# A change to a kernel

A Trainium2 kernel in raw Bass. Each change is traced through the code before it is run; then its result is given, and at the end why.

## The inputs

From the reference program:

~~~python
D_MODEL = 1024
BATCH = 1
SEQ = 256
DEPTH = 2
HEAD_DIM = 64
N_Q_HEADS = 8
N_KV_HEADS = 2
GQA_GROUP = N_Q_HEADS // N_KV_HEADS
WINDOW = 128
ROPE_THETA = 10000.0
RET_HEADS = 4
RET_QK_DIM = 128
RET_V_DIM = 2 * RET_QK_DIM
RET_CHUNK = 128
RET_THETA = 10000.0
D_FF = 4 * D_MODEL
EPS = 1e-6
ATT_Q = N_Q_HEADS * HEAD_DIM
ATT_KV = N_KV_HEADS * HEAD_DIM
RET_QK = RET_HEADS * RET_QK_DIM
RET_V = RET_HEADS * RET_V_DIM
SPLIT_SIZES = (ATT_Q, ATT_KV, ATT_KV, RET_QK, RET_QK, RET_V, RET_V, D_MODEL, D_MODEL)
W_IN = sum(SPLIT_SIZES)
SPLIT_POINTS = tuple(int(v) for v in np.cumsum(SPLIT_SIZES)[:-1])
ATT_WIDTH = D_MODEL // 2
HEAD_DIM_2 = 128
ATT_HEADS = ATT_WIDTH // HEAD_DIM_2
ROT_DIM = HEAD_DIM_2 // 4
ROPE_THETA_2 = 500000.0
MOBA_BLOCK = 256
MOBA_TOPK = 3
Q_CHUNK = 128
POOL_WIDTH = D_MODEL // 2
POOL_WINDOWS = (2, 4, 8, 16)
POOL_GROUPS = len(POOL_WINDOWS)
POOL_GROUP_W = POOL_WIDTH // POOL_GROUPS
EVEN_IN = 4 * ATT_WIDTH + 2 * POOL_WIDTH
S5_STATE = 64
def setup_inputs(seed=0):
    out = dict(first_inputs(seed))
    for name, value in second_inputs(seed + 1).items():
        if name != "x":
            out[name + "_2"] = value
    return out
def setup_inputs(seed=0):
    import zlib
    import numpy as np
    out = dict(_drawn_inputs(seed))
    spreads = {}
    factors = {'o_lam_re_2': 8.0,
     'o_b_re_2': 2.979,
     'o_b_im_2': 3.315,
     'o_c_re_2': 2.919,
     'o_c_im_2': 3.127,
     'o_glu_b_2': 8.0,
     'o_ln_b_2': 8.0}
    for name, (base, spread) in spreads.items():
        noise = np.random.default_rng([zlib.crc32(name.encode()), seed]).standard_normal(out[name].shape)
        drawn = base * np.exp(spread * noise) if base else spread * noise
        out[name] = jnp.asarray(drawn.astype(out[name].dtype))
    for name, factor in factors.items():
        out[name] = (out[name] * factor).astype(out[name].dtype)
    return out
~~~

## The kernel

This version passes the check below. Parts that the changes do not touch are left out, as marked.

~~~python
from contextlib import ExitStack
import concourse.bass as bass
import numpy as np
from concourse import mybir
F32 = mybir.dt.float32
F32R = mybir.dt.float32r
ALU = mybir.AluOpType
ACT = mybir.ActivationFunctionType
AX_X = mybir.AxisListType.X
P = 128
D = 1024
SEQ = 256
# ... lines 13 to 25 left out
RET_QK = 128
# ... lines 27 to 37 left out
CONV_K = 31
HALF = 4
TAPS = 4
TAP_ROWS = 32
TAP_GROUPS = -(-CONV_K // TAPS)
CONV_SPAN = (TAP_GROUPS - 1) * TAPS + SEQ
# ... lines 44 to 107 left out
def shape_constants():
# ... lines 109 to 116 left out
    tabs["att_cos"], tabs["att_sin"] = by_tile(np.cos(ang)), by_tile(np.sin(ang))
    theta = (f(1.0) / (f(10000.0) ** np.linspace(0.0, 1.0, RET_QK // 2, dtype=f))).astype(f)
    ang = pos[:, None] * np.repeat(theta, 2)[None]
    tabs["ret_cos"], tabs["ret_sin"] = by_tile(np.cos(ang)), by_tile(np.sin(ang))
# ... lines 121 to 127 left out
    before = np.where(part[None, :] > part[:, None], 0.0, NEG)
# ... lines 129 to 132 left out
    tabs["att2_cos"], tabs["att2_sin"] = by_tile(np.cos(ang)), by_tile(np.sin(ang))
# ... lines 134 to 146 left out
def build_program(nc, ins, consts, where, out):
    ctx = ExitStack()
    with ctx:
# ... lines 150 to 187 left out
        arena = sb("arena", [P, STACK_AT + 4 * HALF * CONV_SPAN])
        vec = sb("vec", [P, V_COLS])
        conv_w = sb("conv_w", [P, TAP_GROUPS * channels])
# ... lines 191 to 328 left out
        s5_x = [[area(11264 + 2048 * b + 1024 * i, HALF, SEQ) for i in range(2)] for b in range(2)]
        s5_o = [h[:, i, :].rearrange("p (q t) -> p q t", q=HALF) for i in range(2)]
# ... lines 331 to 341 left out
        bank = ctx.enter_context(nc.psum_tensor("bank", [P, 8, 512], F32))
# ... lines 343 to 373 left out
        lo_ready = sem("lo_ready")
# ... lines 375 to 486 left out
        last_sines = sem("last_sines")
        last_turned = sem("last_turned")
# ... lines 489 to 494 left out
        states_ready = sem("states_ready")
        y_done = sem("y_done")
# ... lines 497 to 552 left out
        def rotate_pairs(eng, o, l, t, tmp):
# ... lines 554 to 559 left out
            sin = tab("ret_sin")[:, t * RET_QK:(t + 1) * RET_QK].rearrange("p (d e) -> p d e", e=2)[:, :, 0]
            sin = sin.unsqueeze(1).broadcast_to([P, heads, RET_QK // 2])
# ... lines 562 to 565 left out
            o.mark(eng.tensor_tensor(bp[:, :, :, 0], zp[:, :, :, 1], sin, ALU.mult))
            o.mark(eng.tensor_tensor(bp[:, :, :, 1], zp[:, :, :, 0], sin, ALU.mult))
# ... lines 568 to 571 left out
            eng.tensor_tensor(to[:, :, :, :, 1], a5[:, :, :, :, 1], b5[:, :, :, :, 1], ALU.add).then_inc(rot_done[t], 1)
            eng.wait_ge(rot_done[t], l + 1)
        def rotate_halves(eng, o, l, t, tmp):
# ... lines 575 to 580 left out
            sin = tab("att_sin")[:, t * half:(t + 1) * half].unsqueeze(1).broadcast_to([P, heads, half])
# ... lines 582 to 586 left out
            o.mark(eng.tensor_tensor(b4[:, :, 0, :], z[:, :, 1, :], sin, ALU.mult))
            o.mark(eng.tensor_tensor(b4[:, :, 1, :], z[:, :, 0, :], sin, ALU.mult))
# ... lines 589 to 591 left out
            for e, op in ((0, ALU.subtract), (1, ALU.add)):
# ... lines 593 to 601 left out
        def _(sp):
# ... lines 603 to 776 left out
            for c in range(2):
                for half in range(2):
                    load(square_piece(ins["o_w_out_2"][0], c, half))
                if c == 0:
                    sp.wait_ge(states_ready, HALF)
# ... lines 782 to 792 left out
        def _(pe):
# ... lines 794 to 1008 left out
            def turn_rows(src, ready, need, groups=((0,), (1,), (2, 3)), tiles=range(T)):
                for banks in groups:
# ... lines 1011 to 1293 left out
                        mlp_last(l)
                    else:
                        mlp_down(l, f)
                    if f + 2 < F_GROUPS:
                        mlp_up(l, f + 2)
            mixer_first(0, E_USE, E_PIECE)
            for g in range(1, 3):
                tokens_out(E_USE + g, E_PIECE + 2 * g, 2, hT_hi, hT_lo)
            pool_features(E_USE + 3, E_PIECE + 6)
            pe.wait_ge(q2T_ready, 1)
            pe.wait_ge(k2T_ready, 1)
            for hd in range(ATT2_HEADS):
                pe.matmul(TURN[hd][:, 0:P], q2T[:, hd, 0:P], k2T[:, hd, 0:P], start=True, stop=True)
                last = pe.matmul(TURN[hd][:, P:3 * P], q2T[:, hd, P:SEQ], k2T[:, hd, :], start=True, stop=True)
                last.then_inc(scores2_done, 1)
            features_out(E_USE + 4, E_PIECE + 8, 2, hT_hi, hT_lo)
            def pool_products():
                pe.wait_ge(pool_mean, 1)
                pe.wait_ge(poolw_landed, 16)
                for j in range(HALF):
                    last = pe.matmul(bank[:, (2, 5)[j // 2], (j % 2) * SEQ:(j % 2 + 1) * SEQ], pool_w[:, j, :], pool_m[:, j, :],
                                     start=True, stop=True)
                    if j % 2:
                        last.then_inc(pool_done, 1)
            def values2():
                pe.wait_ge(probs2T_ready, 2)
                for hd in range(ATT2_HEADS):
                    dst = TURN[hd // 2][:, (hd % 2) * SEQ:(hd % 2 + 1) * SEQ]
                    v_at = slice(hd * P, (hd + 1) * P)
                    pe.matmul(dst[:, 0:P], zv[:, 0, v_at], probs2T[:, hd, 0:P], start=True, stop=True)
                    pe.matmul(dst[:, P:SEQ], zv[:, 0, v_at], probs2T[:, hd, P:2 * P], start=True, stop=False)
                    last = pe.matmul(dst[:, P:SEQ], zv[:, 1, v_at], probs2T[:, hd, 2 * P:3 * P], start=False, stop=True)
                    if hd % 2:
                        last.then_inc(pv2_done, 1)
            features_out(E_USE + 5, E_PIECE + 10, 2, hT_hi, hT_lo, after={(0, 1): pool_products, (1, 2): values2})
            tokens_out(E_OUT_USE, E_OUT_PIECE, 2, uT_hi, uT_lo, halves=(1, 0), rows_ready=(2, 4))
            for t in range(T):
                out_ready(E_OUT_USE + 1, t)
                for i in range(2):
                    p = E_OUT_PIECE + 2 + i
                    piece_ready(p)
                    s = p % SPLIT_RING
                    k0, at = (1 - i) * KP, slice(t * P, (t + 1) * P)
                    parts = [(OUT[t], uT_hi[:, k0 + kk, at], uT_lo[:, k0 + kk, at], w_hi[:, s, kk, :], w_lo[:, s, kk, :], False)
                             for kk in range(KP)]
                    last = products(parts, i == 0, i == 1)
                    if t:
                        last.then_inc(piece_used, 1)
                if t == 0:
                    last.then_inc(out0_done, 1)
            odd_first(O_USE + SU, O_PIECE + 2 * SU)
            def turn_su():
                pe.wait_ge(s5_mats, 5)
                for b in range(2):
                    for j in (2 * b, 2 * b + 1):
                        for t in range(T):
                            if b == 0 and j == 0:
                                pe.wait_ge(out_free[t], O_USE + SU + 1)
                            c = (j % 2) * SEQ + t * P
                            last = pe.transpose(SU_T[b][:, c:c + P], su_rows[:, t, j * P:(j + 1) * P], ident)
                    last.then_inc(su_turned, 1)
            def drive(j):
                if j:
                    pe.wait_ge(drive_read, j)
                if j % 2 == 0:
                    pe.wait_ge(su_ready, j // 2 + 1)
                for b in range(2):
                    for q in range(4):
                        rows_q = slice(32 * q, 32 * q + 32)
                        last = pe.matmul(bank[:, 4 + q, b * SEQ:(b + 1) * SEQ], b_mat[rows_q, b, j, :], su[rows_q, j, :],
                                         start=True, stop=True)
                last.then_inc(drive_done, 1)
            def outputs(j):
                pe.wait_ge(states_ready, j + 1)
                if j == HALF - 1:
# ... lines 1369 to 1375 stand in the diff
                    for q in range(4):
                        last = pe.matmul(bank[32 * q:32 * q + 32, 2, 0:SEQ], c_mat[:, m, j, 32 * q:32 * q + 32], states[:, q, :],
                                         start=(i == 0), stop=(i == len(parts) - 1))
                last.then_inc(y_done, 1)
            def convolve(j, groups=range(TAP_GROUPS)):
                if j == 0 and groups[0] == 0:
                    pe.wait_ge(stack_landed, 16 * 4 * TAPS)
                    pe.wait_ge(taps_ready, 4)
                if j % 2 == 0 and groups[0] == 0:
                    pe.wait_ge(out_free[j // 2], O_USE + GD + 1)
                for a in groups:
                    for q in range(4):
                        last = pe.matmul(OUT[j // 2][32 * q:32 * q + 32, (j % 2) * SEQ:(j % 2 + 1) * SEQ], taps(a, 4 * j + q),
                                         conv_stack[:, j, q, TAPS * a:TAPS * a + SEQ], start=(a == 0), stop=(a == TAP_GROUPS - 1),
                                         skip_group_check=True)
                if j % 2:
                    last.then_inc(conv_done, 1)
            def block_out(p, blocks, banks, in_hi, in_lo, first, rows_ready):
                s = p % SPLIT_RING
                for kk in blocks:
                    rows_ready(kk)
                    for j in range(HALF):
                        at = slice(j * P, (j + 1) * P)
                        dst = banks[j // 2][:, (j % 2) * SEQ:(j % 2 + 1) * SEQ]
                        last = products([(dst, w_hi[:, s, kk, at], w_lo[:, s, kk, at], in_hi[:, kk, :], in_lo[:, kk, :], True)],
                                        first and kk == blocks[0] and j % 2 == 0, kk == KP - 1, shared=True)
                        if j == 1 and kk == KP - 1:
                            last.then_inc(out0_done, 1)
                if blocks[-1] == KP - 1:
                    last.then_inc(piece_used, 1)
            features_out(O_USE + CA, O_PIECE + 2 * CA, 2, hT_hi, hT_lo,
                         after={(0, 0): turn_su, (0, 2): lambda: drive(0)})
            features_out(O_USE + CB, O_PIECE + 2 * CB, 2, hT_hi, hT_lo,
                         after={(0, 0): lambda: drive(1)})
            features_out(O_USE + GC, O_PIECE + 2 * GC, 2, hT_hi, hT_lo,
                         after={(0, 0): lambda: drive(2), (0, 1): lambda: outputs(0)})
            features_out(O_USE + GD, O_PIECE + 2 * GD, 2, hT_hi, hT_lo,
# ... lines 1413 to 1422 stand in the diff
            piece_ready(GLU_PIECE)
            block_out(GLU_PIECE, (0,), GLU_BANKS, y_hi, uT_hi, True, y_rows)
            pe.wait_ge(conv_taken, 2)
            for t in range(T):
                for j in range(HALF):
                    last = pe.transpose(bank[:, 4 + t, j * P:(j + 1) * P], conv_out[:, j, t * P:(t + 1) * P], ident)
                last.then_inc(conv_turned, 1)
            block_out(GLU_PIECE, (1, 2), GLU_BANKS, y_hi, uT_hi, False, y_rows)
            piece_ready(GLU_PIECE + 1)
            block_out(GLU_PIECE + 1, (0,), OUT, y_hi, uT_hi, True, y_rows)
            outputs(3)
            block_out(GLU_PIECE + 1, (1,), OUT, y_hi, uT_hi, False, y_rows)
            pe.wait_ge(ln_done, T)
            for j in range(HALF):
                for t in range(T):
                    c = (j % 2) * SEQ + t * P
                    last = pe.transpose(bank[:, 4 + j // 2, c:c + P], conv_tok[:, t, j * P:(j + 1) * P], ident)
                if j % 2:
                    last.then_inc(ln_turned, 1)
            block_out(GLU_PIECE + 1, (2,), OUT, y_hi, uT_hi, False, y_rows)
            block_out(GLU_PIECE, (3,), GLU_BANKS, y_hi, uT_hi, False, y_rows)
            block_out(GLU_PIECE + 1, (3,), OUT, y_hi, uT_hi, False, y_rows)
            piece_ready(PW_PIECE)
            block_out(PW_PIECE, range(KP), PW_BANKS, hT_hi[:, HALF:KD, :], hT_lo[:, HALF:KD, :], True,
                      lambda kk: pe.wait_ge(cat_lo, 4 + kk // 2 + 1))
            def glu_read():
                for t in range(T):
                    pe.wait_ge(out_free[t], GLU_USE + 2)
            for c in range(2):
                tokens_out(O_OUT_USE + c, O_OUT_PIECE + 2 * c, 2, uT_hi, uT_lo, rows_ready=(4 + 2 + 2, 4 + 2 + 4),
                           banks_free=glu_read if c == 0 else None)
        @block.scalar
        def _(act):
            order = Order(act, act_order)
            copy = ACT.Copy
            def split(p):
                if p >= ALL_PIECES:
                    return
                n = AKV_WIDTH if p < DEPTH * PIECES and p % PIECES in (2 * AKV, 2 * AKV + 1) else COLS
                act.wait_ge(raw_landed[RAW_SLOTS[p]], 16 * raw_uses(p))
                if p >= SPLIT_RING:
                    act.wait_ge(piece_used, p - SPLIT_RING + 1)
                act.activation(w_hi[:, p % SPLIT_RING, :, 0:n], raw_at(p)[:, :, 0:n], copy).then_inc(hi_ready, 1)
            def step(p):
                split(p + AHEAD)
            def evacuate(n, dst, func=copy, scale=None, between=None, banks=OUT):
                for t in range(2):
                    if t and between is not None:
                        between()
                    whole(act, n, t)
                    d = dst(t)
                    act.activation(d, banks[t][:, 0:int(np.prod(d.shape[1:]))] if len(d.shape) == 2 else
                                   banks[t].rearrange("p (a b) -> p a b", b=d.shape[2]),
                                   func, scale=1.0 if scale is None else scale(t)).then_inc(out_free[t], 1)
            def squares(n, t, c):
                act.activation(h[:, t, c * COLS:(c + 1) * COLS], x[:, t, c * COLS:(c + 1) * COLS], ACT.Square, scale=D ** -0.5,
                               accum_out=ssq[:, n, t, c:c + 1]).then_inc(sq_done[t], 1)
            def turn_hi(ph, gain=None, scale=1.0, banks=range(4)):
                for i in banks:
                    act.wait_ge(turned, 4 * (ph - 1) + i + 1)
                    if gain is None:
                        last = act.activation(hT_hi[:, 2 * i:2 * i + 2, :], ROWS_T[i].rearrange("p (k t) -> p k t", k=2), copy, scale=scale)
                    else:
                        for k in (2 * i, 2 * i + 1):
                            last = act.activation(hT_hi[:, k, :], ROWS_T[i][:, (k % 2) * SEQ:(k % 2 + 1) * SEQ], copy,
                                                  scale=vec[:, gain + k:gain + k + 1])
                    last.then_inc(turned_hi, 1)
            def tile_hi(m, t):
                for i in range(2):
                    act.wait_ge(turned, tile_turns(m, t, i) - 4)
                    act.activation(hT_hi[:, KP * i:KP * i + KP, t * P:(t + 1) * P], TILE_T[t][i].rearrange("p (k t) -> p k t", k=KP), copy)\
                       .then_inc(turned_hi, 1)
            def first_rows(k):
                return act.activation(hT_hi[:, k, :], xT(k), copy, scale=first_gain[:, k:k + 1])
            act.wait_ge(first_landed, 16)
            act.activation(w_hi[:, 0, 0, :], first_w(0), copy).then_inc(first_hi, 1)
# ... lines 1499 to 1809 left out
        def _(dve):
# ... lines 1811 to 1821 left out
            def row_mean(n, t):
                dve.wait_ge(sq_done[t], 2 * n + 2)
                dve.scalar_tensor_tensor(out=mean[:, n, t:t + 1], in0=ssq[:, n, t, 0:1], scalar=EPS, in1=ssq[:, n, t, 1:2],
                                         op0=ALU.add, op1=ALU.add).then_inc(mean_ready, 1)
# ... lines 1826 to 1894 left out
            def softmax(l, i, between=lambda: None):
# ... lines 1896 to 1899 left out
                for e in range(2):
                    ins_ = dve.scalar_tensor_tensor(out=probs[:, e, :], in0=bank[:, SCORE_BANKS[i][e], 0:384], scalar=float(HEAD) ** -0.5,
                                                    in1=tab("window"), op0=ALU.mult, op1=ALU.add)
# ... lines 1903 to 1915 left out
                order.link(dve.tensor_tensor(den_all[:, :, :], den[:, :, :], sink_exp[:, :, :], ALU.add))
# ... lines 1917 to 1930 left out
            def retention_mean(l, t):
                dve.wait_ge(ret_sq, 2 * l + t + 1)
                dve.tensor_scalar(ret_ms[:, t, :], ret_ss[:, t, :], 4.0 / RET_V, 4.0 * EPS, ALU.mult, ALU.add).then_inc(ret_mean, 1)
# ... lines 1934 to 1995 left out
            def gated(c, z, n, t):
                whole(dve, n, t)
                at = slice(c * COLS, (c + 1) * COLS)
                dve.scalar_tensor_tensor(out=z[:, t, at], in0=z[:, t, at], scalar=1.0, in1=OUT[t],
                                         op0=ALU.add, op1=ALU.mult).then_inc(out_free[t], 1)
            def mlp_square(l, f):
                n = l * USES + USE_UP + f
                for b in range(2):
# ... lines 2004 to 2007 left out
                    dve.tensor_tensor(halves, UP_PAIR[b][:, :, 0:SEQ], halves, ALU.add).then_inc(out_free[b], 1)
# ... lines 2009 to 2015 left out
            def state_angles(part):
# ... lines 2017 to 2019 left out
                sin, cos, tmp = (v[:, at, :].rearrange("p s t -> p (s t)") for v in (s5_sin, s5_cos, s5_tmp))
                order.settle()
                if stage == 0:
# ... lines 2023 to 2027 left out
                    order.mark(dve.tensor_scalar(tmp, sin, ROUND, -ROUND, ALU.add, ALU.add))
                elif stage == 1:
                    order.mark(dve.tensor_tensor(sin, sin, tmp, ALU.subtract))
                elif stage == 2:
                    for i in tiles:
                        order.mark(dve.scalar_tensor_tensor(out=s5_sin[:, i, :], in0=tab("time"), scalar=s5_small[:, 4, i:i + 1],
                                                            in1=s5_sin[:, i, :], op0=ALU.mult, op1=ALU.add))
                elif stage == 3:
                    order.link(dve.tensor_scalar(tmp, sin, ROUND, -ROUND, ALU.add, ALU.add))
                    order.mark(dve.tensor_tensor(sin, sin, tmp, ALU.subtract))
                else:
                    order.link(dve.tensor_scalar(tmp, sin, 0.25, None, ALU.is_gt))
                    dve.scalar_tensor_tensor(out=cos, in0=sin, scalar=0.25, in1=tmp, op0=ALU.add, op1=ALU.subtract)\
# ... lines 2041 to 2043 left out
            def final_means(t):
                dve.wait_ge(sq_done[t], 2 * (fin + 1) + 2)
                first, second = mean[:, fin, t:t + 1], mean[:, fin + 1, t:t + 1]
                order.mark(dve.tensor_tensor(second, ssq[:, fin + 1, t, 0:1], ssq[:, fin + 1, t, 1:2], ALU.add))
                order.link(dve.scalar_tensor_tensor(out=first, in0=ssq[:, fin, t, 0:1], scalar=EPS, in1=ssq[:, fin, t, 1:2],
                                                    op0=ALU.add, op1=ALU.add))
                dve.scalar_tensor_tensor(out=second, in0=first, scalar=EPS, in1=second, op0=ALU.mult, op1=ALU.add)\
# ... lines 2051 to 2059 left out
            def add_mlp(l, t, c):
                at = slice(c * COLS, (c + 1) * COLS)
                return dve.scalar_tensor_tensor(out=x[:, t, at], in0=ACC[t][c], scalar=rstd2[:, l, t:t + 1], in1=x[:, t, at],
                                                op0=ALU.mult, op1=ALU.add)
            for l in range(DEPTH):
# ... lines 2065 to 2076 left out
                for g in range(W_IN_GROUPS):
# ... lines 2078 to 2104 left out
                    if g in (RG0, RG1):
                        for t in range(T):
                            dve.wait_ge(tanh_ready, 4 * l + 2 * (g - RG0) + t + 1)
                            dve.scalar_tensor_tensor(out=z_rg[:, t, (g - RG0) * COLS:(g - RG0 + 1) * COLS], in0=rg_tanh[:, t, :],
                                                     scalar=1.0, in1=OUT[t], op0=ALU.add, op1=ALU.mult).then_inc(out_free[t], 1)
# ... lines 2110 to 2115 left out
                def mixed(c):
                    n = l * USES + USE_YA[c]
                    at = slice(c * COLS, (c + 1) * COLS)
                    for t in range(T):
# ... lines 2120 to 2125 left out
                        dve.tensor_tensor(*parts, ALU.add).then_inc(m_ready, 1)
# ... lines 2127 to 2151 left out
                for c in range(2):
                    step(p + PIECE_O + 2 * c)
                    step(p + PIECE_O + 2 * c + 1)
                    for t in range(T):
                        whole(dve, l * USES + USE_O + c, t)
                        at = slice(c * COLS, (c + 1) * COLS)
                        dve.tensor_tensor(x[:, t, at], OUT[t], x[:, t, at], ALU.add).then_inc(out_free[t], 1)
# ... lines 2159 to 2218 left out
            def rotate_second(g, t):
# ... lines 2220 to 2224 left out
                sin = tab("att2_sin")[:, t * half:(t + 1) * half].unsqueeze(1).broadcast_to([P, ATT2_HEADS, half])
                r = [rot2_tmp[:, i, :].rearrange("p (h d) -> p h d", h=ATT2_HEADS) for i in range(4)]
                order.mark(dve.tensor_tensor(r[0], z1, cos, ALU.mult))
                order.mark(dve.tensor_tensor(r[1], z2, sin, ALU.mult))
                order.mark(dve.tensor_tensor(r[2], z2, cos, ALU.mult))
                order.mark(dve.tensor_tensor(r[3], z1, sin, ALU.mult))
                order.settle()
                order.mark(dve.tensor_tensor(z1, r[0], r[1], ALU.subtract))
                dve.tensor_tensor(z2, r[2], r[3], ALU.add).then_inc(rope2_done, 1)
# ... lines 2234 to 2251 left out
            for i, (a, b, banks) in enumerate(POOL_OUT):
                dve.wait_ge(pool_upper, i + 1)
                rows = pool_in[:, a:b, POOL_PAD:PW]
                last = dve.tensor_tensor(rows, rows, banks[:, :, SEQ:2 * SEQ], ALU.add)
                if i != 1:
                    last.then_inc(out_free[i // 2], 1)
            for hd in range(ATT2_HEADS):
                dve.wait_ge(scores2_done, hd + 1)
                dve.scalar_tensor_tensor(out=probs2[:, hd, :], in0=TURN[hd][:, 0:384], scalar=float(P) ** -0.5,
                                         in1=tab("causal"), op0=ALU.mult, op1=ALU.add).then_inc(scores2_read, 1)
# ... lines 2262 to 2316 left out
            def post_add(n, use, t, ready):
                dve.wait_ge(rstd_ready, stat_count(n, t))
                dve.wait_ge(out_free[t], use + 2)
                for half in range(2):
                    to = slice(half * COLS, (half + 1) * COLS)
                    dve.scalar_tensor_tensor(out=x[:, t, to], in0=h[:, t, to], scalar=rstd[:, n, t:t + 1],
                                             in1=x[:, t, to], op0=ALU.mult, op1=ALU.add).then_inc(ready, 1)
# ... lines 2324 to 2344 left out
            row_mean(n + 1, 1)
            tile_lo(1, 0, 1)
            pre_rows(1)
            p = O_PIECE
            split_half(p + 1, 0)
            tile_lo(1, 1, 0)
            split_half(p + 1, 1).then_inc(lo_ready, 1)
            tile_lo(1, 1, 1)
            dve.memset(conv_in[:, :, 0:CONV_K - 1], 0.0).then_inc(conv_zero, 1)
            dve.memset(conv_in[:, :, CW:CW + 1], 0.0).then_inc(conv_zero, 1)
            dve.wait_ge(s5_tables, 2)
            def turn_back(j):
                dve.wait_ge(drive_done, j + 1)
                if j >= 2:
                    dve.wait_ge(y_done, j - 1)
                re, im = bank[:, 4:8, 0:SEQ], bank[:, 4:8, SEQ:2 * SEQ]
                cos, sin = s5_cos[:, 4 * j:4 * j + 4, :], s5_sin[:, 4 * j:4 * j + 4, :]
                x_re, x_im = s5_x[j % 2]
                order.mark(dve.tensor_tensor(x_re, re, cos, ALU.mult))
                order.mark(dve.tensor_tensor(x_im, im, cos, ALU.mult))
                order.mark(dve.tensor_tensor(im, im, sin, ALU.mult))
                order.mark(dve.tensor_tensor(re, re, sin, ALU.mult))
                order.settle()
                order.mark(dve.tensor_tensor(x_re, x_re, im, ALU.add))
                dve.tensor_tensor(x_im, x_im, re, ALU.subtract).then_inc(drive_read, 1)
                order.settle()
                dve.wait_ge(drive_read, j + 1)
            def scan(j):
                for q in range(4):
                    decay = decays[:, 4 * j + q:4 * j + q + 1].broadcast_to([P, SEQ])
                    for v in s5_x[j % 2]:
                        last = dve.tensor_tensor_scan(v[:, q, :], decay, v[:, q, :], 0.0, ALU.mult, ALU.add)
                last.then_inc(scans_done, 1)
            def outputs(j):
                dve.wait_ge(y_done, j + 1)
                dve.scalar_tensor_tensor(out=y_sum, in0=su[:, j, :], scalar=vec[:, V_D + j:V_D + j + 1],
                                         in1=bank[:, 2, 0:SEQ], op0=ALU.mult, op1=ALU.add).then_inc(y_ready, 1)
            def y_lower(j):
                dve.wait_ge(cat_hi, 4 + j + 1)
                if j == 0:
                    dve.wait_ge(drive_done, HALF)
                dve.tensor_tensor(uT_hi[:, j, :], y_sum, y_hi[:, j, :].bitcast(F32), ALU.subtract).then_inc(y_lo, 1)
            for i in range(2):
                step(p + i)
            dve.wait_ge(s5_decay, 1)
            dve.wait_ge(su_ready, 2)
            order.link(dve.tensor_copy(decays, s5_small[:, 2, :]))
            turn_back(0)
            scan(0)
            step(p + 4)
            turn_back(1)
            scan(1)
            step(p + 5)
            step(p + 6)
            outputs(0)
            turn_back(2)
            step(p + 7)
            y_lower(0)
            scan(2)
            step(p + 8)
            outputs(1)
            turn_back(3)
            y_lower(1)
            scan(3)
            step(p + 9)
            outputs(2)
            y_lower(2)
            j = HALF - 1
            im = s5_x[j % 2][1]
            dve.wait_ge(last_sines, 1)
            dve.tensor_tensor(im, im, s5_cos[:, 4 * j:4 * j + 4, :], ALU.mult).then_inc(last_turned, 1)
            for t in range(T):
                dve.wait_ge(conv_turned, t + 1)
                order.link(dve.bn_stats(ln_stat[:, t, :], bank[:, 4 + t, :]))
                order.link(dve.bn_aggr(ln_mv[:, t, :], ln_stat[:, t, :]))
# ... lines 2420 to 2426 stand in the diff
                                  ALU.subtract, ALU.mult).then_inc(ln_done, 1)
            outputs(3)
            y_lower(3)
            step(GLU_PIECE)
            for b in range(2):
                at = slice(HALF + 2 * b, HALF + 2 * b + 2)
                dve.wait_ge(cat_hi, 8 + b + 1)
                dve.tensor_tensor(hT_lo[:, at, :], conv_act[:, 2 * b:2 * b + 2, :], hT_hi[:, at, :].bitcast(F32), ALU.subtract)\
                   .then_inc(cat_lo, 1)
            for b in range(2):
                whole(dve, GLU_USE, b)
                for j in (2 * b, 2 * b + 1):
                    last = dve.scalar_tensor_tensor(out=glu_a[:, j, :], in0=GLU_BANKS[b][:, (j % 2) * SEQ:(j % 2 + 1) * SEQ],
                                                    scalar=vec[:, V_GLUB + j:V_GLUB + j + 1], in1=gate_c[:, j, :],
                                                    op0=ALU.add, op1=ALU.mult)
                last.then_inc(out_free[b], 1)
            step(GLU_PIECE + 1)
            for b in range(2):
                dve.wait_ge(out_free[b], GLU_USE + 2)
                at = slice(2 * b, 2 * b + 2)
                dve.tensor_tensor(cat_tmp[:, at, :], glu_a[:, at, :], glu_s[:, at, :], ALU.mult).then_inc(cat_tmp_ready, 1)
            for i in range(2):
                cat_lower(8 + 2 + i + 1, uT_lo[:, 2 * i:2 * i + 2, :], uT_hi[:, 2 * i:2 * i + 2, :], cat_tmp[:, 2 * i:2 * i + 2, :])
            for b in range(2):
                whole(dve, PW_USE, b)
                at = slice(2 * b, 2 * b + 2)
                dve.tensor_tensor(cat_tmp[:, HALF + 2 * b:HALF + 2 * b + 2, :].rearrange("p k t -> p (k t)"), PW_BANKS[b],
                                  gate_d[:, at, :].rearrange("p k t -> p (k t)"), ALU.mult).then_inc(out_free[b], 1)
            step(PW_PIECE)
            for i in range(2, 4):
                cat_lower(8 + 2 + i + 1, uT_lo[:, 2 * i:2 * i + 2, :], uT_hi[:, 2 * i:2 * i + 2, :], cat_tmp[:, 2 * i:2 * i + 2, :])
            n = 2 * DEPTH + 4
            step(O_OUT_PIECE)
            dve.wait_ge(g_last_landed, 16)
            for t in range(T):
                post_gain(n, 1, t, 0)
            for i in range(1, 4):
                step(O_OUT_PIECE + i)
            post_gain(n, 1, 0, 1)
            post_add(n, O_OUT_USE, 0, x_final)
            post_gain(n, 1, 1, 1)
            dve.wait_ge(rstd_ready, stat_count(n, 1))
            dve.wait_ge(out_free[1], O_OUT_USE + 2)
            for to in LAST_COLUMNS:
                dve.scalar_tensor_tensor(out=x[:, 1, to], in0=h[:, 1, to], scalar=rstd[:, n, 1:2], in1=x[:, 1, to],
                                         op0=ALU.mult, op1=ALU.add).then_inc(x_final, 1)
        @block.gpsimd
        def _(pool):
            order = Order(pool, pool_order)
            def inverse_root(dst, src, n, done):
                pool.tensor_tensor(dst, src, tab("minus_half")[:, 0:n], ALU.pow).then_inc(done, 1)
            def inverse_roots(n, t, norms):
                pool.wait_ge(mean_ready, stat_count(n, t))
                inverse_root(rstd[:, n:n + norms, t], mean[:, n:n + norms, t], norms, rstd_ready)
            def row_scale(n):
                for t in range(T):
                    inverse_roots(n, t, 1)
            def state_space_turns():
                lam_re, lam_im = vec[:, V_LRE:V_LRE + S5_TILES], vec[:, V_LIM:V_LIM + S5_TILES]
                s = [s5_small[:, i, :] for i in range(16)]
                pool.wait_ge(vec_landed, 16)
                pool.wait_ge(step_ready, 1)
                pool.tensor_tensor(s[0], lam_re, s5_dt[:, :], ALU.mult).then_inc(s5_decay_in, 1)
                order.mark(pool.tensor_tensor(s[1], lam_im, s5_dt[:, :], ALU.mult))
                order.mark(pool.tensor_tensor(s[5], lam_re, lam_re, ALU.mult))
                order.link(pool.tensor_tensor(s[13], lam_im, lam_im, ALU.mult))
                pool.tensor_tensor(s[6], s[5], s[13], ALU.add).then_inc(s5_den, 1)
                order.link(pool.tensor_scalar(s[1], s[1], TO_TURNS, None, ALU.mult))
                order.link(pool.tensor_scalar(s[3], s[1], 4097.0, None, ALU.mult))
                order.link(pool.tensor_tensor(s[4], s[3], s[1], ALU.subtract))
                order.link(pool.tensor_tensor(s[3], s[3], s[4], ALU.subtract))
                pool.tensor_tensor(s[4], s[1], s[3], ALU.subtract).then_inc(s5_turns, 1)
                pool.wait_ge(s5_turns, 1)
            def pool_means():
                pool.wait_ge(pool_zero, 1)
                for b in range(2):
                    pool.wait_ge(out_free[b], E_USE + 4)
                for i in range(2):
                    pool.wait_ge(rows2_stored[i], 16)
                order.link(pool.tensor_tensor(pool_s1[:, :, 1:PW], pool_in[:, :, 1:PW], pool_in[:, :, 0:PW - 1], ALU.add))
                order.link(pool.tensor_tensor(pool_s2[:, :, 3:PW], pool_s1[:, 1:4, 3:PW], pool_s1[:, 1:4, 1:PW - 2], ALU.add))
                order.link(pool.tensor_tensor(pool_s1[:, 2:4, 7:PW], pool_s2[:, 1:3, 7:PW], pool_s2[:, 1:3, 3:PW - 4], ALU.add))
                order.link(pool.tensor_tensor(pool_s2[:, 2, 15:PW], pool_s1[:, 3, 15:PW], pool_s1[:, 3, 7:PW - 8], ALU.add))
                pool.wait_ge(piece_used, E_PIECE)
                for g, w in enumerate(POOL_WINDOWS):
                    win = (pool_s1[:, 0, :], pool_s2[:, 0, :], pool_s1[:, 2, :], pool_s2[:, 2, :])[g]
                    first = tab("pool_first")[:, g * POOL_PAD:(g + 1) * POOL_PAD]
                    at, late = slice(POOL_PAD, 2 * POOL_PAD), slice(2 * POOL_PAD, PW)
                    order.mark(pool.tensor_scalar(pool_m[:, g, POOL_PAD:SEQ], win[:, late], 1.0 / w, None, ALU.mult))
                    order.mark(pool.tensor_tensor(pool_m[:, g, 0:POOL_PAD], win[:, at], first, ALU.mult))
                order.settle()
                pool.tensor_tensor(pool_m[:, :, :], pool_m[:, :, :], pool_in[:, :, POOL_PAD:PW], ALU.subtract).then_inc(pool_mean, 1)
                pool.wait_ge(pool_mean, 1)
            def state_space_matrices():
                pool.wait_ge(s5_tables, 2)
                pool.wait_ge(s5_decay, 1)
                pool.wait_ge(s5_inv, 1)
                pool.wait_ge(s5_landed, 16 * 4)
                lam_re, lam_im = vec[:, V_LRE:V_LRE + S5_TILES], vec[:, V_LIM:V_LIM + S5_TILES]
                s = [s5_small[:, i, :] for i in range(16)]
                order.mark(pool.tensor_tensor(s[8], s[2], s5_cos[:, :, 1], ALU.mult))
                order.link(pool.tensor_tensor(s[9], s[2], s5_sin[:, :, 1], ALU.mult))
                order.link(pool.tensor_scalar(s[8], s[8], -1.0, None, ALU.add))
                order.mark(pool.tensor_tensor(s[10], s[8], lam_re, ALU.mult))
                order.mark(pool.tensor_tensor(s[11], s[9], lam_im, ALU.mult))
                order.mark(pool.tensor_tensor(s[12], s[9], lam_re, ALU.mult))
                order.link(pool.tensor_tensor(s[13], s[8], lam_im, ALU.mult))
                order.mark(pool.tensor_tensor(s[10], s[10], s[11], ALU.add))
                order.link(pool.tensor_tensor(s[12], s[12], s[13], ALU.subtract))
                order.mark(pool.tensor_tensor(s[10], s[10], s[7], ALU.mult))
                order.link(pool.tensor_tensor(s[12], s[12], s[7], ALU.mult))
                f_re, f_im = (v.unsqueeze(2).broadcast_to([P, S5_TILES, S5_IN]) for v in (s[10], s[12]))
                for i, (v, b) in enumerate(((f_re, 0), (f_im, 1), (f_re, 1), (f_im, 0))):
                    order.mark(pool.tensor_tensor(c_bar[:, i, :, :], v, c_in[:, b, :, :], ALU.mult))
                order.settle()
                order.mark(pool.tensor_tensor(c_bar[:, 0, :, :], c_bar[:, 0, :, :], c_bar[:, 1, :, :], ALU.subtract))
                order.link(pool.tensor_tensor(c_bar[:, 2, :, :], c_bar[:, 2, :, :], c_bar[:, 3, :, :], ALU.add))
                for b in range(2):
                    for g in range(2):
                        pool.tensor_scalar(c_pad[:, b, :, g * S5_IN:(g + 1) * S5_IN], c_bar[:, 2 * b, :, :],
                                           tab("odd_group_state")[:, g:g + 1], None, ALU.mult).then_inc(s5_padded, 1)
                        pool.tensor_scalar(b_pad[:, b, :, g * S5_STATE:(g + 1) * S5_STATE], b_in[:, b, :, :],
                                           tab("odd_group_row")[:, g:g + 1], None, ALU.mult).then_inc(s5_padded, 1)
            def stack_taps(stack, a0):
                blocks = stack.shape[1]
                at = slice(a0 * channels, a0 * channels + blocks)
                pool.tensor_tensor(stack, tab("stacked_eye").unsqueeze(1).broadcast_to([P, blocks, TAP_ROWS]),
                                   conv_w[:, at].unsqueeze(2).broadcast_to([P, blocks, TAP_ROWS]), ALU.mult).then_inc(taps_ready, 1)
            def gate_conv():
                for b in range(2):
                    pool.wait_ge(out_free[b], O_USE + CB + 1)
                c_at = conv_in[:, :, CONV_K - 1:CW]
                pool.tensor_tensor(c_at, c_at, gate_d[:, :, :], ALU.mult).then_inc(conv_gated, 1)
            def turn_states(j):
                pool.wait_ge(scans_done, j + 1)
                if j:
                    pool.wait_ge(y_done, j)
                cos, sin = s5_cos[:, 4 * j:4 * j + 4, :], s5_sin[:, 4 * j:4 * j + 4, :]
                for v, o in zip(s5_x[j % 2], s5_o):
                    order.mark(pool.tensor_tensor(o, v, sin, ALU.mult))
                order.settle()
                for i, v in enumerate(s5_x[j % 2]):
                    last = pool.tensor_tensor(v, v, cos, ALU.mult)
                    if i == 0 or j in SUMMED:
                        order.mark(last)
                if j in SUMMED:
                    order.settle()
                    last = pool.tensor_tensor(s5_x[j % 2][1], s5_x[j % 2][1], s5_o[0], ALU.add)
                last.then_inc(states_ready, 1)
# ... lines 2576 to 2586 stand in the diff
            row_scale(0)
            for l in range(DEPTH):
                for t in range(T):
                    pool.wait_ge(ret_mean, 2 * l + t + 1)
                    order.link(pool.tensor_tensor(ret_rstd[:, t, :], ret_ms[:, t, :], tab("minus_half")[:, 0:RET_HEADS], ALU.pow))
                    pool.tensor_scalar(ret_rstd[:, t, :], ret_rstd[:, t, :], rstd[:, 2 * l, t:t + 1], None, ALU.mult)\
                        .then_inc(ret_scale, 1)
                row_scale(2 * l + 1)
                if l == DEPTH - 1:
                    state_space_turns()
                if l < DEPTH - 1:
                    row_scale(2 * l + 2)
            for t in range(T):
                inverse_roots(2 * DEPTH, t, 2)
            pool.wait_ge(conv_w_landed, 16)
            pool.wait_ge(tables_landed, 16)
            pool.wait_ge(s5_angles, 2)
            pool.wait_ge(out_free[1], E_USE + 2)
            stack_taps(stack_a[:, 0:4 * channels, :], 0)
            pool_means()
            state_space_matrices()
            pool.wait_ge(scores2_read, ATT2_HEADS)
            stack_taps(stack_a[:, 4 * channels:, :], 4)
            for t in range(T):
                for n in (2 * DEPTH + 2, 2 * DEPTH + 3):
                    inverse_roots(n, t, 1)
            pool.wait_ge(piece_used, O_PIECE)
            pool.wait_ge(turned_lo, tile_turns(1, T - 1, 1))
            stack_taps(stack_b[:, :, :], 5)
            stack_taps(stack_c[:, :, :], 7)
            def split(p):
                pool.wait_ge(hi_ready, p + 1)
                pool.tensor_tensor(w_lo[:, p % SPLIT_RING, :, :], raw_at(p),
                                   w_hi[:, p % SPLIT_RING, :, :].bitcast(F32), ALU.subtract).then_inc(lo_pool_ready, 1)
            for p in POOL_PIECES[:2]:
                split(p)
            turn_states(0)
            gate_conv()
            turn_states(1)
            piece_split(pool, O_PIECE + 2 * GD + 1)
            split(POOL_PIECES[2])
            turn_states(2)
            turn_last_states()
            pool.wait_ge(ln_var_ready, 1)
            inverse_root(ln_rstd[:, :], ln_var[:, :], T, ln_scale)
            row_scale(2 * DEPTH + 4)
OUT_SHAPE = (1, SEQ, D)
def stacked_taps(dw):
    rows = np.zeros((TAP_GROUPS * TAPS, dw.shape[2]), dw.dtype)
    rows[:CONV_K] = dw[0]
    rows = rows.reshape(TAP_GROUPS, TAPS, dw.shape[2] // TAP_ROWS, TAP_ROWS)
    return np.ascontiguousarray(rows.transpose(1, 3, 0, 2).reshape(P, P))
PACKED = ("g_mix", "g_mlp", "o_lam_re_2", "o_lam_im_2", "e_pool_scale_2", "o_d_2", "o_glu_b_2", "o_ln_g_2", "o_ln_b_2",
          "sinks", "o_log_dt_2")
GROUP_MATRICES = ("o_b_re_2", "o_b_im_2", "o_c_re_2", "o_c_im_2")
def packed_vectors(inputs):
    parts = [np.asarray(inputs[name]).reshape(-1, P).T for name in PACKED[:9]]
    parts.append(np.broadcast_to(np.asarray(inputs["sinks"]).reshape(1, -1), (P, DEPTH * Q_HEADS)))
    parts.append(np.repeat(np.asarray(inputs["o_log_dt_2"]).reshape(S5_TILES, 2), S5_STATE, axis=1).T)
    return np.ascontiguousarray(np.concatenate(parts, axis=1))
def first_rows(x, g_mix, w_in):
    rows = np.asarray(x)[0].reshape(SEQ, KD, P).transpose(2, 1, 0)
    w = np.asarray(w_in)[0][:, W_IN_START[0]:W_IN_START[0] + COLS].reshape(KD, P, COLS).transpose(1, 0, 2)
    parts = []
    for i, (xs, ws) in enumerate(FIRST_PARTS):
        blocks = [rows[:, k] for k in xs] + [w[:, k] for k in ws]
        if i == 0:
            blocks.insert(0, np.asarray(g_mix)[0].reshape(KD, P).T)
        parts.append(np.concatenate(blocks, axis=1).reshape(-1))
    return np.concatenate(parts)
def kernel(**inputs):
    import concourse.bacc as bacc
    from concourse.bass_utils import run_bass_kernel_spmd
    nc = bacc.Bacc("TRN2", target_bir_lowering=False, num_devices=1, dynamic_dma_scratch_size=SCRATCH)
    arrays, ins = {}, {}
# ... lines 2662 to 2679 left out
~~~

## The check

Each version is built for the chip and then run in the instruction-level simulator with its race detector on. The run must end, and the outputs must be finite and agree with the reference within bounds. A version can fail by a data race, a semaphore race, a deadlock, NaN or inf, wrong values, a read of memory that it has not written, or a refusal by the build. The simulator fills memory that was never written with NaN and refuses most reads of bytes that still belong to an earlier tile.

## Change 1, to the kernel above

~~~diff
--- before.py
+++ after.py
@@ -1369,7 +1369,7 @@
                     pe.wait_ge(last_turned, 2)
                 if j:
                     pe.wait_ge(y_lo, j)
-                parts = [(0, s5_x[j % 2][0]), (1, s5_o[1]), (2, s5_x[j % 2][1])]
+                parts = [(0, s5_x[j % 2][0]), (1, s5_o[0 if j == HALF - 1 else 1]), (2, s5_x[j % 2][1])]
                 if j not in SUMMED:
                     parts.insert(2, (2, s5_o[0]))
                 for i, (m, states) in enumerate(parts):
@@ -1413,10 +1413,10 @@
                          after={(0, HALF - 1): lambda: drive(3), (1, 0): lambda: outputs(1)})
             convolve(0)
             convolve(1)
-            convolve(2, range(0, TAP_GROUPS - 1))
+            convolve(2)
+            convolve(3, range(0, 3))
             outputs(2)
-            convolve(2, range(TAP_GROUPS - 1, TAP_GROUPS))
-            convolve(3)
+            convolve(3, range(3, TAP_GROUPS))
             def y_rows(kk):
                 pe.wait_ge(y_lo, kk + 1)
             pe.wait_ge(drive_read, HALF)
@@ -2420,7 +2420,7 @@
             dve.tensor_scalar(ln_var[:, :], ln_mv[:, :, 1], EPS, None, ALU.add).then_inc(ln_var_ready, 1)
             dve.wait_ge(last_sines, 2)
             dve.wait_ge(last_turned, 1)
-            dve.tensor_tensor(im, im, s5_o[0], ALU.add).then_inc(last_turned, 1)
+            dve.tensor_tensor(im, im, s5_o[1], ALU.add).then_inc(last_turned, 1)
             dve.wait_ge(ln_scale, 1)
             for t in range(T):
                 dve.tensor_scalar(conv_tok[:, t, :], bank[:, 4 + t, :], ln_mv[:, t, 0:1], ln_rstd[:, t:t + 1],
@@ -2576,11 +2576,12 @@
             def turn_last_states():
                 j = HALF - 1
                 pool.wait_ge(scans_done, j + 1)
-                pool.wait_ge(y_done, j)
+                pool.wait_ge(states_ready, j)
                 cos, sin = s5_cos[:, 4 * j:4 * j + 4, :], s5_sin[:, 4 * j:4 * j + 4, :]
                 x_re, x_im = s5_x[j % 2]
-                pool.tensor_tensor(s5_o[1], x_im, sin, ALU.mult).then_inc(last_sines, 1)
-                pool.tensor_tensor(s5_o[0], x_re, sin, ALU.mult).then_inc(last_sines, 1)
+                pool.tensor_tensor(s5_o[0], x_im, sin, ALU.mult).then_inc(last_sines, 1)
+                pool.wait_ge(y_done, j)
+                pool.tensor_tensor(s5_o[1], x_re, sin, ALU.mult).then_inc(last_sines, 1)
                 pool.wait_ge(last_sines, 2)
                 pool.tensor_tensor(x_re, x_re, cos, ALU.mult).then_inc(states_ready, 1)
             pool.wait_ge(ident_landed, 16)
~~~

### Trace

1. The hunks in order.
 - PE `outputs(j)`: for j == 3 the m=1 operand becomes `s5_o[0]` instead of `s5_o[1]`. It writes bank 2, columns 0:256.
 - PE convolution order: `convolve(2)` now runs whole, `convolve(3)` is cut into `range(0, 3)` and `range(3, TAP_GROUPS)`, and `outputs(2)` stands between the two cuts. This touches `OUT[1]` and semaphore `conv_done`.
 - DVE: the last addition into `im` reads `s5_o[1]` instead of `s5_o[0]`.
 - Pool `turn_last_states`: the second wait becomes `states_ready >= 3`, the `x_im*sin` product goes to `s5_o[0]`, `y_done >= 3` moves behind it, and the `x_re*sin` product goes to `s5_o[1]`.

2. Roles of the two scratch halves. Pool writes `s5_o[0] = x_im*sin` and then `s5_o[1] = x_re*sin`. For j = 3, PE pairs m=1 with `s5_o[0]`, which is `x_im*sin`, as `s5_o[1]` was before. DVE computes `im = im*cos + s5_o[1]`, which is `x_im*cos + x_re*sin`, as before. In `turn_states`, the zip of `s5_x` with `s5_o` gives `s5_o[1] = x_im*sin` for j = 0..2, and the operand expression keeps index 1 there. The three renamings agree.

3. Does the in-place product on DVE still follow Pool's read of `x_im`? DVE waits `last_sines >= 1` before `im * cos`, and the first increment is still on the product that reads `x_im`. The addition sits behind `dve.wait_ge(last_sines, 2)`, the increment of the product that writes `s5_o[1]`, and behind its own `last_turned >= 1`. Pool waits `last_sines >= 2` before overwriting `x_re`. PE's j = 3 output waits `states_ready >= 4` and `last_turned >= 2`. The fourth `states_ready` comes from Pool after `last_sines >= 2`, so the write of `s5_o[0]` is complete as well.

4. Who may still use `s5_o[0]` when Pool now writes it before `y_done >= 3`? On Pool, `turn_states(2)` last reads it in its sum if 2 is in `SUMMED`. The increment `last.then_inc(states_ready, 1)` is on that very sum, so `states_ready >= 3` closes that reuse. On PE, `outputs(2)` reads `s5_o[0]` only through `if j not in SUMMED`. The definition of `SUMMED` is in the omitted part, so whether 2 belongs to it cannot be settled here. `s5_o[1]`, which PE always reads for j = 2, is overwritten only after `y_done >= 3`. This place gives no finding from printed lines.

5. Can the new waits lock? `states_ready` reaches 3 from Pool's own earlier instructions. `y_done` reaches 3 when PE runs `outputs(2)`, which needs `states_ready >= 3` and `y_lo >= 2`. DVE issues `y_lower(1)` before `scan(3)`, without needing `last_sines`. Pool can therefore pass both waits, and no cycle appears in the printed part of this chain.

6. Now the convolution loop. `TAP_GROUPS = -(-31 // 4) = 8`, so groups run 0..7. `convolve(2)` writes `OUT[1]` columns 0:256, 8 groups by 4 quadrants, start at a = 0 and stop at a = 7. `convolve(3, range(0, 3))` writes columns 256:512 with a = 0, 1, 2. The later call writes the same columns with a = 3..7 and stops at a = 7.
 - Operand legality does not change: same shapes, 256 columns per matmul, stack slices up to 28 + 256 = 284, which is `CONV_SPAN`.
 - Entry waits: the j = 2 wait on `out_free[1]` still comes first, and the resumed call with groups[0] = 3 needs no entry wait.

7. Could the start flag of `convolve(3)` spoil `convolve(2)`? The Trainium skill's PSUM page states that the first matmul's flag clears written-bits over the bank and the quadrants written, not data. `convolve(2)` has finished all 8 groups before a = 0 of j = 3, so nothing adds to its columns again. After `outputs(2)` the groups 3..7 add to columns 256:512. `outputs(2)` clears bits only in bank 2. The earlier order also held an open group in `OUT[1]` across `outputs(2)`, so if `OUT[1]` were bank 2 that version's last `convolve(2)` group would have overwritten its partial sums. The arithmetic of the split stands if no one intrudes.

8. What does each call signal? The end of `convolve` is outside the group loop:
 `if j % 2:` / `last.then_inc(conv_done, 1)`.
 It tests j, not whether `TAP_GROUPS - 1` has been reached. Counting calls before the change: `convolve(0)` none, `convolve(1)` gives 1, both cuts of j = 2 none, `convolve(3)` gives 2. The earlier cut was harmless because it was in an even j.

9. The same count after the change: `convolve(1)` gives 1, `convolve(2)` none, `convolve(3, range(0, 3))` gives 2 at its a = 2, q = 3 matmul, and `convolve(3, range(3, 8))` gives 3. Bank `OUT[1]` now reports completion with 5 of 8 tap groups missing, 20 matmuls in all.

10. Does a consumer act on the value 2? The reader's lines are left out. Its target can still be bounded: in the passing version `conv_done` never exceeded 2, so no wait that had to be met could ask for 3, and value 1 was reached before j = 3 wrote anything. A correct read of `OUT[1]` through this semaphore had to use 2. PE later waits `conv_taken >= 2` before transposing `conv_out`, so such readers do exist. Nothing printed raises a target to 3.

11. Is another order available to protect the reader? After the early increment, PE waits `states_ready >= 3` and `y_lo >= 2` in `outputs(2)`, then writes `OUT[1]` 20 more times. Neither wait involves the bank's reader. The reader's wait on 2 is met at a = 2, so it can read `OUT[1]` before or during groups 3..7. The PSUM page gives no hardware arbitration between TensorE writing and another engine reading one bank and quadrant; it requires a semaphore guard. The increments all come from PE, in its order, so the wait always meets the second one: this is a memory race, not a race on the semaphore.

12. Weighing. The swap of the scratch halves is consistent, with one point resting on the unseen `SUMMED`. The split of `convolve(3)` across the unchanged `conv_done` increment leaves the evacuation of `OUT[1]` unordered with PE's writes for groups 3..7. Truncated sums would be a consequence, but the race detector should meet the unordered PSUM read and write first. Extra increments do not starve a greater-or-equal wait, so a hang is unlikely. The forecast is a data race on `OUT[1]`.

Verdict before the run: it fails with a data race (chance of passing: 4 in 100).

### Result

The version failed with a data race.

~~~text
RaceCondition: Single-core race (core 0)
WRITE(arena) without proper synchronization with prior op READ(arena) which is PE instruction #4842, but this WRITE is only synchronized with PE instructions through #4829. The current op is SDMA packets on HWDGE queue of SP (qSPDynamicHW) engines 0,1,2,3,4,5,6,7,8,9,10,11,12,13,14,15 (#311 on engine 0).
Prior Instruction I-6086 :  PE Matmult out=[dt.float32@bank_set+768:[[4096, 32], [1, 256]]] in=[dt.float32@arena_set+23000:[[24124, 128], [1, 256]], dt.float32@const_set+2088:[[2984, 128], [1, 32]]] start_tensor_calc=False stop_tensor_calc=False tile_size=(128, 32) tile_position=(0, 0) 
Current Instruction I-597 :  SP DMACopy wait:S[lo_ready]>=152 out=[dt.float32@arena_set+22016:[[24124, 128], [512, 4], [1, 512]]] in=[dt.float32@in_o_w_out_2_set+524288:[[1024, 128], [131072, 4], [1, 512]]] queue=qSPDynamicHW mode=Copy oob_is_err=True cce_op=AluOpType.bypass single_packet=False ant_dge_precooked=True  update:S[raw_landed3]+=16
~~~

## Trying a fix

Steps 8 and 9 found it: `conv_done` reaches 2 after `convolve(3, range(0, 3))`. PE #4829 is likely that increment; twelve `outputs(2)` matmuls later, #4842 reads `conv_stack` for j = 3, a = 3. The `o_w_out_2` DMA likely trusts the early count and overwrites those bytes.

~~~diff
--- before.py
+++ after.py
@@ -1389,5 +1389,5 @@
                                          conv_stack[:, j, q, TAPS * a:TAPS * a + SEQ], start=(a == 0), stop=(a == TAP_GROUPS - 1),
                                          skip_group_check=True)
-                if j % 2:
+                if j % 2 and groups[-1] == TAP_GROUPS - 1:
                     last.then_inc(conv_done, 1)
             def block_out(p, blocks, banks, in_hi, in_lo, first, rows_ready):
~~~

The first cut of `convolve(3)` ends at group 2 and signals nothing; `convolve(1)` and the second cut end at group 7, so `conv_done` totals 2 again and covers every stack read. `outputs(2)` preceded that second increment before the change too, so no new waiting cycle appears. Twelve matmuls in `outputs(2)` fit 2 being in `SUMMED`, which favours the early `s5_o[0]` write. A hidden user of that scratch half is the remaining risk. Chance of passing: 91 in 100.

The patched version passed the check.

The pass confirms that holding back the second `conv_done` increment removes the reported race. The guard cures the fault: it restores the count's meaning and adds no order beyond that. Both the cut of `convolve(3)` and the scratch swap stay, though no run tested either alone. The path from `conv_done` to the DMA remains a guess at left-out lines, and the patched version was not run on a chip.

## Why change 1 failed

A completion count must follow the last access it stands for; this rule comes from the code. Matmuls complete in program order, per the Trainium skill's TensorE page, so an increment on the last group's last matmul also covers the earlier stack reads. Before the change only the even j = 2 was cut, and `convolve(3)` ran whole. A chip could be harmed too: by the detector's report nothing ordered the load behind those reads, so late taps may multiply weights.

The trace in hindsight. Step 8 decided it, with step 9's counts: the increment tests j, not the last tap group. The early signal was found, but the reported pair was another.

Step 12, "should meet the unordered PSUM read and write first": the message names SBUF, the arena read by PE and overwritten by a weight load. The trace never followed the `conv_stack` operand to its next writer.

Step 7, "would have overwritten its partial sums": both use columns 0:256, so in bank 2 `outputs(2)` would have done that and set the bits, and the last group would have added. The message puts `OUT[1]` in bank 1.

Steps 10 and 11 rested on a left-out reader; that PSUM race is likely, not reported. The patched version's guard removes the early signal for both. Its pass, with the matmul count in the section on the fix, eases step 4's doubt about `SUMMED`.

To carry over. When a loop of matmuls is cut into several calls, check which call carries the completion increment. Follow that semaphore to the reuse of the inputs in SBUF as well as to the reader of the PSUM result.
